# Six-layer hybrid sequence model with convolution, attention, delta-rule and feed-forward layers

A Trainium2 kernel in Tile, and a series of changes to it. Each change is traced through the code, then its result is given.

The kernel runs its layers in order over a 512-token, 1024-wide activation that is kept feature-major in 128-partition chunks. Weights arrive as units through `Stream`: the SP queue loads a raw tile, ScalarE and VectorE split it into a high and a low half, and `mm3` adds three TensorE products into one PSUM bank. In `gdn_layer` every head is a set of Python generators, and `Weave` decides in which order their instructions are written, with tokens that stand for banks and slots and with `put` and `until` for values. `projections` takes the weight units strictly one after another, one for `rates` and then one for each entry of `todo`, so the layout that `pack` writes must follow the same order. The framework derives the semaphores between engines from the reads and writes of each tile, and reuses the slots of a tag once the earlier tile has been read for the last time.

## The inputs

The reference program's inputs, by name, type and shape:

~~~text
x: float32 [1, 512, 1024]
positions: int32 [1, 512]
norm_w: float32 [4, 1024]
final_norm_w: float32 [1024]
conv_w_in: float32 [1, 1024, 4096]
conv_w_conv: float32 [1, 3, 1024]
conv_w_out: float32 [1, 1024, 1024]
fox_w_in: float32 [1, 1024, 4104]
fox_b_f: float32 [1, 8]
fox_w_out: float32 [1, 1024, 1024]
gdn_w_in: float32 [1, 1024, 4112]
gdn_w_conv: float32 [1, 4, 3072]
gdn_a_log: float32 [1, 8]
gdn_dt_bias: float32 [1, 8]
gdn_norm_w: float32 [1, 128]
gdn_w_out: float32 [1, 1024, 1024]
swa_w_in: float32 [1, 1024, 2560]
swa_sinks: float32 [1, 16]
swa_w_out: float32 [1, 1024, 1024]
mem_2: float32 [1, 256, 1024]
g_mix_2: float32 [1, 1024]
w_in_2: float32 [1, 1024, 7176]
ml_conv_w_2: float32 [1, 4, 1024]
ml_conv_b_2: float32 [1, 1024]
ml_b_i_2: float32 [1, 4]
ml_b_f_2: float32 [1, 4]
ml_g_out_2: float32 [1, 4, 128]
g_mem_2: float32 [1, 1024]
w_mem_kv_2: float32 [1, 1024, 1024]
xa_g_q_2: float32 [1, 128]
xa_g_k_2: float32 [1, 128]
w_sb_out_2: float32 [1, 512, 1024]
w_ml_out_2: float32 [1, 512, 1024]
w_xa_out_2: float32 [1, 512, 1024]
w_o_2: float32 [1, 1024, 1024]
g_ffn_2: float32 [1, 1024]
w_up_2: float32 [1, 1024, 5632]
ff_conv_w_2: float32 [1, 3, 5632]
ff_conv_b_2: float32 [1, 5632]
w_down_2: float32 [1, 2816, 1024]
~~~

## The kernel

This version passes the check below. Parts that the changes do not touch are left out, as marked.

~~~python
import math
from collections import OrderedDict
from contextlib import ExitStack, contextmanager
import numpy as np
import concourse.bass as bass
from concourse import mybir
F32 = mybir.dt.float32
F32R = mybir.dt.float32r
BF16 = mybir.dt.bfloat16
I32 = mybir.dt.int32
AF = mybir.ActivationFunctionType
ALU = mybir.AluOpType
AX = mybir.AxisListType
PSUM = bass.MemoryType.PSUM
DRAM = bass.MemoryType.DRAM
P = 128
S = 512
D = 1024
NK = 8
NT = 4
EPS = 1e-6
NEG = -1e30
NW = 3
NZ = 3
def fm_units(w, order):
    kk, n = w.shape
    u = w.reshape(kk // P, P, n // P, P).transpose(2, 1, 0, 3)
    u = u.reshape(n // P, P, kk)
    return u[np.asarray(order)]
def tm_units(w):
    kk, n = w.shape
    u = w.reshape(kk // 256, 2, P, n // 512, 512).transpose(3, 0, 2, 1, 4)
    return u.reshape(-1, P, 1024)
def small_units(w):
    kk, n = w.shape
    return w.reshape(kk // P, P, n).transpose(1, 0, 2).reshape(P, -1)
def head_rows(v):
    v = np.asarray(v)
    return np.tile(v, P // v.shape[0]).reshape(P, 1)
def cols_of(v):
    return np.asarray(v).reshape(-1, P).T
def rep_of(v):
    v = np.asarray(v).reshape(1, -1)
    return np.broadcast_to(v, (P, v.shape[1]))
def pack(inp):
    g = {k: np.asarray(v) for k, v in inp.items()}
    out = OrderedDict()
    out["xT"] = np.ascontiguousarray(g["x"][0].T).reshape(NK, P, S)
    w = g["conv_w_in"][0]
    order = [b * 8 + j for j in range(8) for b in (0, 1, 2, 3)]
    out["w0"] = np.concatenate([fm_units(w, order), fm_units(g["conv_w_out"][0], range(8))])
    w = g["fox_w_in"][0]
    order = [b * 8 + j for j in range(8) for b in (0, 1, 3)]
    out["w1"] = np.concatenate([
        tm_units(w[:, 2048:3072]), fm_units(w[:, :4096], order), fm_units(g["fox_w_out"][0], range(8))])
    out["w1f"] = small_units(w[:, 4096:])
    w = g["gdn_w_in"][0]
    order = [b * 8 + j for j in range(8) for b in ((1, 2, 0, 3) if j < 8 - NZ else (1, 2, 0))] + list(range(32 - NZ, 32))
    out["w2"] = np.concatenate([
        fm_units(w[:, :4096], order),
        fm_units(g["gdn_w_out"][0], range(8))])
    ba = np.zeros((D, 40), np.float32)
    ba[:, 0:8] = w[:, 4096:4104]
    ba[:, 32:40] = w[:, 4104:4112]
    out["w2f"] = small_units(ba)
    w = g["swa_w_in"][0]
    out["w3"] = np.concatenate([
        tm_units(w[:, 1024:1536]), tm_units(w[:, :1024]), fm_units(w[:, 1536:], range(8)),
        fm_units(g["swa_w_out"][0], range(8))])
    out["pos"] = np.ascontiguousarray(g["positions"][0].reshape(NT, P).T)
    w = g["w_mem_kv_2"][0]
    out["w4m"] = tm_units(w)
    out["memT"] = np.ascontiguousarray(g["mem_2"][0].T).reshape(NK, P, 256).transpose(1, 0, 2)
    w = g["w_in_2"][0]
    blk = lambda at, n: fm_units(w[:, at:at + n], range(n // P))
    alt = lambda a, b: np.stack([a, b], axis=1).reshape(-1, P, 1024)
    gates = blk(4104, 3072)
    out["w4"] = np.concatenate([
        blk(3592, 512),
# ... lines 80 to 132 left out
    cons = {
        "c": OrderedDict(
            ident=np.eye(P),
            ones=np.ones((P, P)),
            freq=np.tile(inv, (P, 1)),
# ... lines 138 to 168 left out
class Stream:
    def __init__(self, kb, look=NW - 1):
        self.kb, self.look = kb, look
        self.plan, self.ready, self.pos, self.done = [], [], 0, 0
        self.slot, self.unit = 0, None
    def add(self, src, n, base=0):
        for i in range(n):
            self.plan.append(src if n == 1 else src[base + i])
    def fetch(self):
# ... lines 178 to 181 left out
        raw = kb.wp.tile([P, 1024], F32, tag="raw", name=f"raw{i}", bufs=3)[:, :n]
        nc.sync.dma_start(raw, self.plan[i])
        hi = kb.wp.tile([P, 1024], F32R, tag="whi", name=f"whi{i}", bufs=NW)[:, :n]
        lo = kb.wp.tile([P, 1024], F32R, tag="wlo", name=f"wlo{i}", bufs=NW)[:, :n]
# ... lines 186 to 188 left out
    def load(self, i):
        assert i == self.done
        self.done += 1
        n = self.plan[i].shape[-1]
        raw = self.kb.wp.tile([P, 1024], F32, tag="raw", name=f"raw{i}", bufs=3)[:, :n]
        self.kb.nc.sync.dma_start(raw, self.plan[i])
        self.ready.append((raw, None))
    def upper(self, i):
        kb, (raw, _) = self.kb, self.ready[i]
        hi = kb.wp.tile([P, 1024], F32R, tag="whi", name=f"whi{i}", bufs=NW)[:, :raw.shape[1]]
        kb.nc.scalar.copy(hi, raw)
        self.ready[i] = raw, hi
    def lower(self, i):
        kb, (raw, hi) = self.kb, self.ready[i]
        lo = kb.wp.tile([P, 1024], F32R, tag="wlo", name=f"wlo{i}", bufs=NW)[:, :raw.shape[1]]
        kb.nc.vector.tensor_sub(lo, raw, hi.bitcast(F32))
        self.ready[i] = hi, lo
    def take(self):
        r = self.ready[self.pos]
        self.ready[self.pos] = None
        self.pos += 1
        return r
    def tile(self):
        if self.slot % 8 == 0:
            self.unit = self.next()
        c = slice(self.slot % 8 * P, (self.slot % 8 + 1) * P)
        self.slot += 1
        return self.unit[0][:, c], self.unit[1][:, c]
    def next(self):
        while self.done < min(self.pos + 1 + self.look, len(self.plan)):
            self.fetch()
        r = self.ready[self.pos]
        self.ready[self.pos] = None
        self.pos += 1
        return r
TPEN, FPEN = 0.4, 0.2
class Weave:
    LATENCY = {"PE": 0.25, "ACT": 0.15, "DVE": 0.12, "POOL": 0.2}
    def __init__(self, **banks):
        self.now = 0.0
        self.free_at = dict.fromkeys(self.LATENCY, 0.0)
        self.banks = {k: [0.0] * n for k, n in banks.items()}
        self.at, self.val = {}, {}
        self.chains = []
        self.busy = dict.fromkeys(self.LATENCY, 0.0)
        self.table = None
        self.loads = 0
    def begin(self, chain, rank=1, filler=False):
        c = [self.now, chain, None, rank, filler]
        self.chains.append(c)
        self.resume(c)
    def resume(self, c):
        self.now = c[0]
        c[2] = next(c[1], None)
        if c[2] is None:
            self.chains.remove(c)
    def put(self, key, val=True):
        self.at[key], self.val[key] = self.now, val
    def release(self, bank):
        self.banks[bank].append(self.now)
    def start(self, c):
        what = c[2]
        if what[0] == "until":
            return max([c[0]] + [self.at.get(k, math.inf) for k in what[1:]])
        if what[0] == "sleep":
            return c[0]
        if what[0] == "take":
            return max(c[0], min(self.banks[what[1]], default=math.inf))
        t = max(c[0], self.free_at[what[0]])
        if len(what) > 2 and what[2]:
            t = max(t, min(self.banks[what[2]], default=math.inf))
        if len(what) > 3 and what[3] != self.table:
            t += TPEN
        return t + FPEN if c[4] else t
    def run(self):
        while self.chains:
            c = min(self.chains, key=lambda c: (self.start(c), c[3]))
            t = self.start(c)
            assert t < math.inf, [(c[2], c[0]) for c in self.chains]
            what = c[2]
            if what[0] == "until":
                c[0] = t
            elif what[0] == "sleep":
                c[0] = t + what[1]
            elif what[0] == "take":
                self.banks[what[1]].remove(min(self.banks[what[1]]))
                c[0] = t
            else:
                t -= FPEN if c[4] else 0.0
                if len(what) > 2 and what[2]:
                    self.banks[what[2]].remove(min(self.banks[what[2]]))
                if len(what) > 3 and what[3] != self.table:
                    self.table = what[3]
                    self.loads += 1
                    t += 1.28 - TPEN
                end = t + what[1]
                self.free_at[what[0]] = end
                self.busy[what[0]] += what[1]
                c[0] = end + (0.0 if c[4] else self.LATENCY[what[0]])
            self.resume(c)
class KB:
    def __init__(self, ctx, tc, aps, off, coff):
        self.ctx, self.tc, self.nc, self.aps = ctx, tc, tc.nc, aps
        self.off, self.coff = off, coff
        pool = lambda *a, **k: ctx.enter_context(tc.tile_pool(*a, **k))
        self.cp = pool(name="cp", bufs=1)
        self.wp = pool(name="wp", bufs=4)
        self.ap = pool(name="ap", bufs=1)
        self.gs = pool(name="gs", bufs=2)
        self.pj = pool(name="pj", bufs=3, space=PSUM)
        self.uid = 0
        self.lp = self.sp = self.pa = self.stage = None
        self.stage = ("pa", 4)
        nc = self.nc
        a = aps["cols"]
        self.cols = self.cp.tile([P, a.shape[1]], F32, name="cols")
        nc.scalar.dma_start(self.cols, a)
        self.cons = {}
        self.load_cons("c", self.cp)
        self.ident = self.con("ident")
        self.ones = self.con("ones")
        self.nhalf = self.cp.tile([P, 16], F32, name="nhalf")
        nc.gpsimd.memset(self.nhalf, -0.5)
        self.W = Stream(self)
        self.dp = pool(name="dp", bufs=1, space=DRAM)
        self.identb = self.cp.tile([P, P], BF16, name="identb")
        nc.vector.tensor_copy(self.identb, self.ident)
    def load_cons(self, grp, pool):
        a = self.aps[grp]
        t = pool.tile([P, -(-a.shape[1] // 16) * 16], F32, name=f"cons_{grp}")[:, :a.shape[1]]
        self.nc.gpsimd.dma_start(t, a)
        self.cons[grp] = t
    def col(self, key, j=None):
        o, n = self.off[key]
        return self.cols[:, o:o + n] if j is None else self.cols[:, o + j:o + j + 1]
    def con(self, key):
        grp, o, n = self.coff[key]
        return self.cons[grp][:, o:o + n]
    def n(self, s):
        self.uid += 1
        return f"{s}{self.uid}"
    @contextmanager
    def scope(self, cons=None, banks=5):
        old = self.lp, self.sp, self.pa, self.stage
        with ExitStack() as c:
            self.stage = ("pa", banks)
            if banks:
                self.pa = c.enter_context(self.tc.tile_pool(name=self.n("pa"), bufs=banks, space=PSUM))
            self.lp = c.enter_context(self.tc.tile_pool(name=self.n("lp"), bufs=2))
            self.sp = c.enter_context(self.tc.tile_pool(name=self.n("sp"), bufs=4))
            if cons:
                self.load_cons(cons, self.lp)
            yield
        self.lp, self.sp, self.pa, self.stage = old
    def big(self, name, dt=F32, bufs=2, shape=None):
        shape = list(shape or [P, S])
        if len(shape) > 2 or shape[1] % 16 == 0:
            return self.lp.tile(shape, dt, tag=name, name=self.n(name), bufs=bufs)
        n = shape[1]
        return self.lp.tile([shape[0], -(-n // 16) * 16], dt, tag=name, name=self.n(name), bufs=bufs)[:, :n]
    def glob(self, name, dt=F32, bufs=1):
        return self.ap.tile([P, S], dt, tag=name, name=self.n(name), bufs=bufs)
    def small(self, shape, name, bufs=4, dt=F32):
        return self.sp.tile(shape, dt, tag=name, name=self.n(name), bufs=bufs)
    def acc(self, name="pj"):
        return self.pj.tile([P, S], F32, tag="pj", name=self.n(name))
    def att(self, name="pa"):
        tag, bufs = self.stage
        return self.pa.tile([P, S], F32, tag=tag, name=self.n(name), bufs=bufs)
    def mm3(self, out, a, b, start, stop):
        nc = self.nc
        (ah, al), (bh, bl) = a, b
        nc.tensor.matmul(out, ah, bh, start=start, stop=False)
        nc.tensor.matmul(out, ah, bl, start=False, stop=False)
        self.last = nc.tensor.matmul(out, al, bh, start=False, stop=stop)
    def split(self, src, name, scale=None, bufs=8, new=None):
        nc = self.nc
        new = new or self.big
        hi = new(name + "h", F32R, bufs)
        lo = new(name + "l", F32R, bufs)
        if scale is None:
            nc.scalar.copy(hi, src)
            nc.vector.tensor_sub(lo, src, hi.bitcast(F32))
        else:
            nc.scalar.activation(hi, src, AF.Copy, scale=scale)
            nc.vector.scalar_tensor_tensor(lo, src, scale, hi.bitcast(F32), ALU.mult, ALU.subtract)
        return hi, lo
    def fm(self, h, nk=NK):
        wh, wl = self.W.next()
        ps = self.acc()
        for k in range(nk):
            c = slice(k * P, (k + 1) * P)
            self.mm3(ps, (wh[:, c], wl[:, c]), h[k], k == 0, k == nk - 1)
        return ps
    def fm_tiles(self, h):
        ps = self.acc()
        for k in range(len(h)):
            self.mm3(ps, self.W.tile(), h[k], k == 0, k == len(h) - 1)
        return ps
# ... lines 388 to 400 left out
    def norm_begin(self):
        self.h, self.sq = [], None
# ... lines 403 to 414 left out
    def rstd_col(self, sq, n, scale=None, nt=NT):
# ... lines 416 to 419 left out
        m = self.gs.tile([P, NT], F32, tag="ms", name=self.n("ms"))
# ... lines 421 to 426 left out
        rc = self.gs.tile([P, 16], F32, tag="rcol", name=self.n("rcol"), bufs=3)[:, :NT]
# ... lines 428 to 439 left out
    def norm_end(self):
        self.rc = self.rstd_col(self.sq, D)
        self.rb = self.col_bcast(self.rc, "rb")
    def silu_z(self, bufs=3):
        nc = self.nc
        zps = self.fm(self.h)
        z = self.big("z", bufs=bufs)
        nc.vector.tensor_mul(z, zps, self.rb)
        nc.scalar.activation(z, z, AF.Silu)
        return z
# ... lines 450 to 458 left out
    def gate(self, y, z, col=None):
        nc = self.nc
        gg = self.big("gg", bufs=1)
        if col is None:
            nc.vector.tensor_mul(gg, y, z)
        else:
            nc.vector.scalar_tensor_tensor(gg, y, col, z, ALU.mult, ALU.mult)
        return self.split(gg, "g")
    def load_x(self, k):
        x = self.glob("x", bufs=3)
        self.nc.sync.dma_start(x, self.x[k])
        return x
    def out_proj(self, g, gain, scale=None, done={}):
        nc = self.nc
        self.norm_begin()
        new = [None] * NK
        for m in range(NK):
            x = self.load_x(m)
            if scale is not None:
                nc.vector.scalar_tensor_tensor(x, x, self.col("nwf", m), scale, ALU.mult, ALU.mult)
            ps = done[m] if m in done else self.fm_tiles(g)
            nc.vector.tensor_add(x, ps, x)
            if gain is None:
                nc.sync.dma_start(self.aps["out"][m], x)
                continue
            new[m] = self.dp.tile([P, S], F32, name=self.n("xd"), tag="xd", bufs=16)
            nc.sync.dma_start(new[m], x)
            if gain == "nwf":
                self.norm_chunk_final(x, m)
            else:
                self.norm_chunk(x, self.col(gain, m))
        self.x = new
# ... lines 491 to 517 left out
    def bcast_rows(self, rows, n, name):
        nc = self.nc
        d = self.dp.tile([n, S], F32, name=self.n(name))
        nc.gpsimd.dma_start(d, rows)
        def get(r, bufs=2):
            b = self.big(name, bufs=bufs)
            nc.sync.dma_start(b, d[r:r + 1, :].to_broadcast([P, S]))
            return b
        return get
    def small_fm(self, n, h):
        hi, lo = self.W.next()
        ps = self.acc()
        for k in range(NK):
            c = slice(k * n, (k + 1) * n)
            self.mm3(ps[:n, :], (hi[:, c], lo[:, c]), h[k], k == 0, k == NK - 1)
        return ps
    def fox_layer(self):
# ... lines 535 to 537 left out
        H = 8
# ... lines 539 to 543 left out
        def values(half):
            ps = self.tm(h)
            for t in range(NT):
                v[half][t] = self.big("v", bufs=8)
                nc.scalar.activation(v[half][t], ps[t], AF.Copy, scale=rc[:, t:t + 1])
# ... lines 549 to 605 left out
    def neg_log_sigmoid(self, x, n):
# ... lines 607 to 614 left out
        return a
    def conv_taps(self, u, key, j, n, name="y", bias=None, bufs=2):
        nc = self.nc
        y = self.big(name, bufs=bufs)
# ... lines 619 to 625 left out
    def t4(self, src, name, dst=None):
        ps = self.att(name)
        for t in range(NT):
            c = slice(t * P, (t + 1) * P)
            self.nc.tensor.transpose(ps[:, c], src[:, c], self.ident)
        return ps
    def sumsq4(self, ps, name, tmp="sqs"):
        nc = self.nc
        s = self.big(tmp, bufs=1)
        nc.scalar.activation(s, ps, AF.Square)
        r = self.small([P, NT], name)
        nc.vector.tensor_reduce(r, s.rearrange("p (t d) -> p t d", t=NT), AX.X, ALU.add)
        return r
    def rsqrt_small(self, r, scale, eps, name, n=NT):
        nc = self.nc
        m = self.small([P, n], name + "m")
        nc.vector.tensor_scalar(m, r, scale, eps, ALU.mult, ALU.add)
        o = self.small([P, n], name)
        nc.gpsimd.tensor_tensor(o, m, self.nhalf[:, :n], ALU.pow)
        return o
    def gdn_layer(self):
        nc = self.nc
        h, W = self.h, self.W
        H, NO = 8, 3
        blk = [slice(t * P, (t + 1) * P) for t in range(NT)]
        v4 = lambda a: a.rearrange("p (t d) -> p t d", t=NT)
        strict = self.con("strict").unsqueeze(1).to_broadcast([P, NT, P])
        causT = self.con("causT").unsqueeze(1).to_broadcast([P, NT, P])
        us = [self.big(f"u{i}", bufs=1, shape=[P, S + 3]) for i in range(2)]
        for u in us:
            nc.gpsimd.memset(u[:, 0:3], 0.0)
        wv = self.weave = Weave(pj=3, pa=2, pb=1, po=1, pc=1, bi=1, ui=1, w=NW - (W.done - W.pos), raw=3, u=2, z=2, heads=3, y0=3, y1=4, y2=4, d=3)
        g = [None] * H
        uq = list(us)
        def bank(tag, bufs, name):
            self.stage = (tag, bufs)
            return self.att(name)
        def t4(src, tag, bufs, name):
            self.stage = (tag, bufs)
            return self.t4(src, name)
        def norm():
            yield "sleep", 1.5
            yield "PE", 0.95, "pa"
            ps = bank("pa", 2, "ms")
            for t in range(NT):
                nc.tensor.matmul(ps[:, t:t + 1], self.sq[:, blk[t]], self.ones[:, 0:1], start=True, stop=True)
            yield "DVE", 0.15
            m = self.gs.tile([P, NT], F32, tag="ms", name=self.n("ms"))
            nc.vector.tensor_scalar(m, ps[:, :NT], 1.0 / D, EPS, ALU.mult, ALU.add)
            wv.release("pa")
            yield "POOL", 1.2
            rc = self.gs.tile([P, 16], F32, tag="rcol", name=self.n("rcol"), bufs=3)[:, :NT]
            nc.gpsimd.tensor_tensor(rc, m, self.nhalf[:, :NT], ALU.pow)
            self.rc = rc
            yield "DVE", 0.8
            dg = self.glob("sq")
            for t in range(NT):
                nc.vector.tensor_scalar_mul(dg[:, blk[t]], self.ident, rc[:, t:t + 1])
            yield "PE", 0.95, "pa"
            ps = bank("pa", 2, "bc")
            nc.tensor.matmul(ps, self.ones, dg, start=True, stop=True)
            yield "ACT", 0.6
            self.rb = self.glob("rb")
            nc.scalar.copy(self.rb, ps)
            wv.release("pa")
            wv.put("rb")
        def rates(bps):
# ... lines 693 to 699 left out
            A = slice(32, 40)
# ... lines 701 to 705 left out
            nc.scalar.preload_act_table_set("natural_log_exp_and_others")
            nc.scalar.activation(la[A], la[A], AF.Exp, scale=-1.0)
            nc.scalar.activation(la[A], la[A], AF.Ln, bias=1.0)
            ea = self.small([P, 1], "ea")
            nc.scalar.activation(ea[A], self.col("gal")[A], AF.Exp)
            yield "DVE", 4.0
            nc.vector.tensor_scalar(rows[:8], rows[:8], 0.5, 0.5, ALU.mult, ALU.add)
# ... lines 713 to 715 left out
            for t in range(NT):
                nc.vector.tensor_tensor_scan(rows[A, blk[t]], self.ones[A], lb[A, blk[t]], 0.0, ALU.mult, ALU.add)
            self.Gb = self.bcast_rows(rows[A], H, "Gb")
            wv.put("Gb")
            yield "PE", 0.35, "pa"
            gps = bank("pa", 2, "gc")
            for t in range(NT):
                nc.tensor.transpose(gps[:, t * 40:(t + 1) * 40], rows[:, blk[t]], self.ident[:40, :40])
            yield "DVE", 0.7
            gc = self.small([P, NT, 16], "cols", 1)
            gv = gps[:, :NT * 40].rearrange("p (t c) -> p t c", t=NT)
            nc.vector.tensor_copy(gc[:, :, 0:8], gv[:, :, 0:8])
            nc.vector.tensor_copy(gc[:, :, 8:16], gv[:, :, 32:40])
            wv.release("pa")
            ng = self.small([P, NT, H], "ng", 1)
            nc.vector.tensor_scalar_mul(ng, gc[:, :, 8:16], -1.0)
            nb = self.small([P, NT, H], "nb", 1)
            nc.vector.tensor_scalar_mul(nb, gc[:, :, 0:8], -1.0)
            yield "ACT", 0.2, None, "exp"
            nbe = self.small([P, NT, H], "nbe", 1)
            nc.scalar.activation(nbe, gc[:, :, 8:16], AF.Exp)
            yield "DVE", 0.15
            nc.vector.tensor_mul(nbe, nbe, nb)
            wv.put("rates", (gc, ng, nb, nbe))
        def conv_silu(ps, i, hd):
            yield "until", "rb"
            yield "take", f"y{i}"
            yield "DVE", 0.65, "u"
            u = uq.pop(0)
            nc.vector.tensor_mul(u[:, 3:], ps, self.rb)
            wv.release("pj")
            key = "gw"
            j = i * 8 + hd
            y = self.big(f"y{i}", bufs=4 if i else 3)
            yield "DVE", 0.5
            nc.vector.tensor_scalar_mul(y, u[:, 0:S], self.col(f"{key}0", j))
            for t in range(1, 4):
                yield "DVE", 0.71
                nc.vector.scalar_tensor_tensor(y, u[:, t:t + S], self.col(f"{key}{t}", j), y, ALU.mult, ALU.add)
            yield "ACT", 0.6, None, "silu"
            nc.scalar.activation(y, y, AF.Silu)
            return y, u
        def give(u):
            uq.append(u)
            wv.release("u")
        def keys(ps, hd):
            kT, u = yield from conv_silu(ps, 1, hd)
            sq = u[:, 3:]
            yield "take", "heads"
            yield "PE", 0.5, "pa"
            kps = t4(kT, "pa", 2, "kt")
# ... lines 767 to 802 left out
            X = yield from self.block_inverses(dc)
# ... lines 804 to 808 left out
            E = yield from self.unit_inverse_T(dc, X)
# ... lines 810 to 864 left out
            for t in range(NT):
                nc.scalar.activation(on[:, blk[t]], ops[:, blk[t]], AF.Copy, scale=ro[:, t:t + 1])
            wv.release("po")
            for b in ("heads", "d", "y0", "y1", "y2"):
                wv.release(b)
            yield "PE", 0.5, "pc"
            ot = t4(on, "pc", 1, "ot")
            if hd < H - NZ:
                yield "until", ("z", hd)
                yield from gated(ot, wv.val["z", hd], hd, self.col("gon"))
                wv.release("pc")
                wv.release("z")
            else:
                yield "ACT", 0.6
                o = self.big("o", bufs=NZ)
                nc.scalar.activation(o, ot, AF.Copy, scale=self.col("gon"))
                wv.release("pc")
                wv.put(("o", hd), o)
        def gated(y, z, hd, col=None):
            yield "DVE", 0.7
            gg = self.big("gg", bufs=1)
            if col is None:
                nc.vector.tensor_mul(gg, y, z)
            else:
                nc.vector.scalar_tensor_tensor(gg, y, col, z, ALU.mult, ALU.mult)
            yield "ACT", 0.6
            hi, lo = self.big("gh", F32R, 8), self.big("gl", F32R, 8)
            nc.scalar.copy(hi, gg)
            yield "DVE", 0.65
            nc.vector.tensor_sub(lo, gg, hi.bitcast(F32))
            g[hd] = hi, lo
            wv.put(("g", hd))
        def squares(ops, so, c, hd, t):
            yield "ACT", 0.4
            jk = self.small([P, P], "jk", 1)
            nc.scalar.activation(jk, ops[:, c], AF.Square, accum_out=so[:, t:t + 1])
            wv.put(("so", hd, t))
        def decays(hd):
            yield "until", "rates"
            yield "take", "d"
            gc, ng, nb, nbe = wv.val["rates"]
            G = self.Gb(hd, 3)
            dc, dT = self.big("dc", bufs=3), self.big("dT", bufs=3)
            yield "sleep", 6.0
            yield "POOL", 1.3
            nc.gpsimd.tensor_sub(v4(dc), strict, v4(G))
            yield "POOL", 1.3
            nc.gpsimd.tensor_add(v4(dT), causT, v4(G))
            yield "DVE", 0.1
            kd = self.small([P, NT], "kd")
            nc.vector.tensor_add(kd, v4(G)[:, :, P - 1], ng[:, :, hd])
            yield "ACT", 3.4, None, "exp"
            nc.scalar.activation(kd, kd, AF.Exp)
            for t in range(NT):
                nc.scalar.activation(dc[:, blk[t]], dc[:, blk[t]], AF.Exp, bias=gc[:, t, 8 + hd:9 + hd])
                nc.scalar.activation(dT[:, blk[t]], dT[:, blk[t]], AF.Exp, bias=ng[:, t, hd:hd + 1])
            nc.scalar.activation(G, G, AF.Exp)
            yield "POOL", 0.4
            eg = self.small([P, NT], "eg")
            nc.gpsimd.tensor_copy(eg, v4(G)[:, :, P - 1])
            wv.put(("d", hd), (dc, dT, kd, eg, G))
        def values(ps, hd):
            vT, u = yield from conv_silu(ps, 2, hd)
            give(u)
            yield "until", "rates"
            gc = wv.val["rates"][0]
            yield "PE", 0.5, "pa"
            vps = t4(vT, "pa", 2, "vt")
            yield "ACT", 1.2
            for t in range(NT):
                nc.scalar.activation(vT[:, blk[t]], vps[:, blk[t]], AF.Copy, scale=gc[:, t, hd:hd + 1])
            wv.release("pa")
            wv.put(("v", hd), vT)
        def queries(ps, hd):
            qT, u = yield from conv_silu(ps, 0, hd)
            sq = u[:, 3:]
            yield "ACT", 0.6
# ... lines 942 to 956 left out
            for t in range(NT):
                nc.tensor.matmul(kq[:, blk[t]], knT[:, blk[t]], qT[:, blk[t]], start=True, stop=True)
            yield "DVE", 0.65
            At = dT
# ... lines 961 to 963 left out
            nc.gpsimd.tensor_mul(qT, qT, G)
            wv.put(("q", hd), (At, qT, e2))
        def gates(ps, hd):
            yield "until", "rb"
            yield "take", "z"
            yield "DVE", 0.65
            z = self.big("z", bufs=2)
            nc.vector.tensor_mul(z, ps, self.rb)
            wv.release("pj")
            yield "ACT", 0.6, None, "silu"
            nc.scalar.activation(z, z, AF.Silu)
            wv.put(("z", hd), z)
            if hd >= H - NZ:
                yield "until", ("o", hd)
                yield from gated(wv.val["o", hd], z, hd)
                wv.release("z")
        todo = [(f, hd) for hd in range(H) for f in ((keys, values, queries, gates) if hd < H - NZ else (keys, values, queries))]
        todo += [(gates, hd) for hd in range(H - NZ, H)]
        first = W.pos
        def weights():
            for i in range(W.done, first + len(todo) + 1 + NO + 2):
                yield "take", "raw"
                W.load(i)
                wv.begin(halves(i), 1)
        def halves(i):
            yield "sleep", 4.0
            n = W.plan[i].shape[-1] / 1024
            yield "ACT", 0.1 + 0.87 * n, "w"
            W.upper(i)
            yield "DVE", 0.1 + 1.08 * n
            W.lower(i)
            wv.release("raw")
            wv.put(("w", i))
        def projections():
            for n, (f, hd) in enumerate([(rates, None)] + todo):
                i = first + n
                if i >= loaded:
                    yield "until", ("w", i)
                wh, wl = W.take()
                m = 40 if f is rates else P
                yield "take", "pj"
                ps = self.acc()
                for k in range(NK):
                    yield "PE", 0.70
                    c = slice(k * m, (k + 1) * m)
                    self.mm3(ps[:m, :], (wh[:, c], wl[:, c]), h[k], k == 0, k == NK - 1)
                wv.release("w")
                if f is rates:
                    wv.begin(rates(ps), 0)
                else:
                    if f is keys:
                        wv.begin(decays(hd), hd + 2)
                    wv.begin(f(ps, hd), hd + 2)
            for m in range(NO):
                wv.begin(outs(m, first + len(todo) + 1 + m), 21 + m, True)
        def outs(m, i):
            yield "until", ("w", i)
            wh, wl = W.take()
            yield "take", "pj"
            outp[m] = ps = self.acc()
            for k in range(H):
                yield "until", ("g", k)
                yield "PE", 0.70
                self.mm3(ps, (wh[:, blk8[k]], wl[:, blk8[k]]), g[k], k == 0, k == H - 1)
            wv.release("w")
        outp = {}
        blk8 = [slice(k * P, (k + 1) * P) for k in range(H)]
        loaded = W.done
        E = mybir.EngineType
        with self.tc.manual_schedule(engines={E.PE, E.Activation, E.DVE, E.Pool, E.SP}):
            wv.begin(weights(), 1)
            wv.begin(norm(), 0)
            wv.begin(projections(), 20, True)
            wv.run()
        self.stage = ("pa", 2)
        self.out_proj(g, "nw3", done=outp)
    def block_inverses(self, N):
        nc = self.nc
        B = 16
        v4 = lambda a: a.rearrange("p (t d) -> p t d", t=NT)
        yield "ACT", 1.0
        d1 = self.small([P, NT, 2, B], "d1", 1)
        for r in range(4):
            c = slice(32 * r, 32 * r + 32)
            nc.scalar.copy(d1[c].rearrange("p t a b -> p t (a b)"), v4(N)[c, :, c])
        yield "DVE", 0.4
        half = self.con("half").rearrange("p (a b) -> p a b", a=2).unsqueeze(1).to_broadcast([P, NT, 2, B])
        nc.vector.tensor_mul(d1, d1, half)
        d2 = self.small([P, NT, B], "d2", 2)
        nc.vector.tensor_add(d2, d1[:, :, 0], d1[:, :, 1])
        dd = self.dp.tile([P, NT * B], F32, name=self.n("dd"), tag="dd", bufs=2)
        nc.sync.dma_start(dd, d2.rearrange("p t b -> p (t b)"))
        lb = self.small([P, B, NT, B], "lb", 1)
        src = dd.rearrange("(b i) f -> b (i f)", i=B).unsqueeze(1).to_broadcast([P // B, B, B * NT * B])
        nc.sync.dma_start(lb.rearrange("p i t j -> p (i t j)"), src)
        yield "POOL", 0.4
        X = self.small([P, NT, B], "X", 2)
        nc.gpsimd.tensor_copy(X, self.con("e16").unsqueeze(1).to_broadcast([P, NT, B]))
        tmp = self.small([P, NT, B], "tmp", 1)
        yield "sleep", 9.5
        for j in range(B - 1):
            yield "DVE", 0.51
            n = B - 1 - j
            for a in (slice(0, 2), slice(2, 4)):
                nc.vector.tensor_mul(tmp[:, a, :n], lb[:, j + 1:, a, j].rearrange("p i t -> p t i"), X[:, a, j:j + 1].to_broadcast([P, 2, n]))
            for a in (slice(0, 2), slice(2, 4)):
                nc.vector.tensor_add(X[:, a, j + 1:], X[:, a, j + 1:], tmp[:, a, :n])
        return X
    def unit_inverse_T(self, N, X):
        nc, wv = self.nc, self.weave
        v4 = lambda a: a.rearrange("p (t d) -> p t d", t=NT)
        def bank(name):
            self.stage = ("pb", 1)
            return self.att(name)
        yield "POOL", 1.1
        off = self.small([P, S], "off", 1)
        nc.gpsimd.tensor_mul(v4(off), v4(N), self.con("off16").unsqueeze(1).to_broadcast([P, NT, P]))
        for s in (16, 32, 64):
            X2 = self.big("E", shape=[P, NT, P]) if s == 64 else self.small([P, NT, 2 * s], f"X{2 * s}", 1)
            if s == 16:
                yield "DVE", 0.65
                full = self.small([P, S], "Dm", 1)
                nb = P // s
                nc.vector.tensor_mul(full.rearrange("p (t b i) -> p t b i", t=NT, i=s), X.unsqueeze(2).to_broadcast([P, NT, nb, s]),
                                     self.con(f"bd{s}").rearrange("p (b i) -> p b i", i=s).unsqueeze(1).to_broadcast([P, NT, nb, s]))
                yield "PE", 0.5, "pb"
                self.stage = ("pb", 1)
                ps = self.t4(full, "Dt")
                yield "ACT", 0.6
                Dm = full
                nc.scalar.copy(Dm, ps)
                wv.release("pb")
                yield "PE", 0.95, "pb"
                zp = bank("z")
                z = self.small([P, NT * s], "zt", 1)
                for t in range(NT):
                    nc.tensor.matmul(zp[:, t * s:(t + 1) * s], off[:, t * P:(t + 1) * P], X[:, t], start=True, stop=True)
                yield "ACT", 0.25
                nc.scalar.copy(z, zp[:, :NT * s])
                wv.release("pb")
                yield "ACT", 0.3
                nc.scalar.activation(X2[:, :, :s], X, AF.Copy, scale=self.con(f"even{s}"))
                yield "PE", 0.95, "pb"
                ep = bank("e")
                for t in range(NT):
                    nc.tensor.matmul(ep[:, t * s:(t + 1) * s], Dm[:, t * P:(t + 1) * P], z[:, t * s:(t + 1) * s], start=True, stop=True)
                yield "DVE", 0.25
                ev = ep[:, :NT * s].rearrange("p (t c) -> p t c", t=NT)
                nc.vector.scalar_tensor_tensor(X2[:, :, s:], X, self.con(f"odd{s}"), ev, ALU.mult, ALU.add)
                wv.release("pb")
            else:
                yield "ACT", 0.35
# ... lines 1116 to 1142 left out
            X = X2
        return X.rearrange("p t c -> p (t c)")
    def rope_tables(self):
        nc = self.nc
        with ExitStack() as c:
            tp = c.enter_context(self.tc.tile_pool(name="rope", bufs=1))
            pi = tp.tile([P, NT], I32, name="pos_i")
            nc.gpsimd.dma_start(pi, self.aps["pos"])
            pf = tp.tile([P, NT], F32, name="pos_f")
            nc.vector.tensor_copy(pf, pi)
            ang = tp.tile([P, NT, 32], F32, name="ang")
# ... lines 1154 to 1158 left out
            for name, quarter in (("sin", 0.0), ("cos", 0.25)):
                k = tp.tile([P, NT, 32], F32, name=f"k_{name}")
                r = self.cp.tile([P, NT, 32], F32, name=f"rope_{name}")
# ... lines 1162 to 1296 left out
    def norm_chunk_final(self, x, m):
        nc = self.nc
        if m == 0:
            self.gg = self.cp.tile([P, 32], F32, name="gg_mix")[:, :NK]
# ... lines 1301 to 1310 left out
    def norm_end_final(self):
# ... lines 1312 to 1314 left out
        rc = self.gs.tile([P, 16], F32, tag="rcol", name=self.n("rcol"), bufs=3)[:, :NT]
# ... lines 1316 to 1319 left out
    def mem_split(self, pool):
        nc = self.nc
        hi, lo = pool.tile([P, NK, 256], F32R, name="mem_hi"), pool.tile([P, NK, 256], F32R, name="mem_lo")
        self.mem_sq = ss = pool.tile([P, 256], F32, name="mem_sq")
# ... lines 1324 to 1363 left out
    def xa_heads(self):
        nc = self.nc
        out = []
        with self.scope():
            for hd in range(4):
# ... lines 1369 to 1410 left out
                y = self.yp.tile([P, S], F32, tag="y", name=self.n("y"), bufs=12)
# ... lines 1412 to 1414 left out
    def ml_heads(self):
# ... lines 1416 to 1418 left out
        H = 4
        with self.scope():
            self.stage = ("s", 3)
            ps = self.small_fm(36, h)
            A, F = slice(0, 4), slice(32, 36)
# ... lines 1424 to 1439 left out
            M = self.big("M", bufs=1, shape=[4, S])
# ... lines 1441 to 1467 left out
            for hd in range(H):
# ... lines 1469 to 1526 left out
                y = self.yp.tile([P, S], F32, tag="y", name=self.n("y"), bufs=12)
# ... lines 1528 to 1530 left out
    def sb_heads(self):
# ... lines 1532 to 1534 left out
        with self.scope():
# ... lines 1536 to 1549 left out
            for p in range(4):
# ... lines 1551 to 1555 left out
                ops = self.pa.tile([P, S], F32, tag="o", name=self.n("o"), bufs=1)
                sps = [None] * NT
                for b in reversed(range(NT)):
                    w = S - b * P
                    z2 = self.pa.tile([P, 2, S], F32, tag="z", name=self.n("z"), bufs=2)
# ... lines 1561 to 1594 left out
                y = self.yp.tile([P, S], F32, tag="y", name=self.n("y"), bufs=12)
# ... lines 1596 to 1598 left out
    def mix_layer(self):
        nc = self.nc
        with self.scope("c4", banks=0):
            self.yp = self.lp
            self.xa_memory()
            with self.scope(banks=1):
                self.norm_end_final()
            ys = [None] * 3
            ys[2] = self.xa_heads()
            ys[1] = self.ml_heads()
            ys[0] = self.sb_heads()
            with self.scope(banks=0):
                ysp = [[self.split(y, f"y{i}", bufs=4) for y in yy] for i, yy in enumerate(ys)]
                mg = []
                for m in range(0, NK, 2):
                    gt = []
                    for j in range(2):
                        for b in range(3):
                            ps = self.fm(self.h)
                            t = self.big("gt", bufs=6)
                            nc.vector.tensor_mul(t, ps, self.rb)
                            nc.scalar.activation(t, t, AF.Tanh, scale=0.5)
                            gt.append(t)
                    acc = [self.yp.tile([P, S], F32, tag="y", name=self.n("acc"), bufs=12) for _ in range(2)]
                    for b in range(3):
                        for j in range(2):
                            ps = self.fm_tiles(ysp[b])
                            t = gt[3 * j + b]
                            if b == 0:
                                nc.vector.scalar_tensor_tensor(acc[j], t, 1.0, ps, ALU.add, ALU.mult)
                            else:
                                nc.vector.scalar_tensor_tensor(t, t, 1.0, ps, ALU.add, ALU.mult)
                                nc.gpsimd.tensor_add(acc[j], acc[j], t)
                    mg += acc
            with self.scope(banks=0):
                self.out_proj([self.split(a, "mg", 0.5) for a in mg], "gffn", self.rb1)
    def ffn_layer(self):
        nc = self.nc
        self.norm_end()
        us = [self.big(f"u{i}", F32, 1, [P, S + 2]) for i in range(3)]
        for u in us:
            nc.gpsimd.memset(u[:, 0:2], 0.0)
        g = []
        n = 0
        for j in range(22):
            ys = []
            for i in range(2):
                ps = self.fm(self.h)
                u = us[n % 3]
                n += 1
                nc.vector.tensor_mul(u[:, 2:], ps, self.rb)
                y = self.conv_taps(u, "ffw", i * 22 + j, 3, f"y{i}", self.col("ffb", i * 22 + j))
                ys.append(y)
            nc.scalar.activation(ys[1], ys[1], AF.Silu)
            nc.vector.tensor_mul(ys[0], ys[0], ys[1])
            g.append(self.split(ys[0], "g", bufs=22))
        self.out_proj(g, None)
def build(tc, aps, off, coff, layers=range(6)):
    with ExitStack() as ctx:
        kb = KB(ctx, tc, aps, off, coff)
        nc = tc.nc
        W = kb.W
# ... lines 1661 to 1677 left out
        for i in range(4):
            if i in layers:
                if i == 3:
                    kb.mp = ctx.enter_context(tc.tile_pool(name="mp", bufs=1))
# ... lines 1682 to 1685 left out
        if 4 in layers:
            if 3 not in layers:
                kb.mp = ctx.enter_context(tc.tile_pool(name="mp", bufs=1))
# ... lines 1689 to 1696 left out
def kernel(**inputs):
# ... lines 1698 to 1703 left out
    for k, v in arrays.items():
        aps[k] = nc.dram_tensor(f"in_{k}_dram", v.shape, mybir.dt.from_np(v.dtype), kind="ExternalInput").ap()
    aps["out"] = nc.dram_tensor("out_0_dram", (NK, P, S), F32, kind="ExternalOutput").ap()
# ... lines 1707 to 1712 left out
~~~

## The check

Each version is built for the chip and then run in the instruction-level simulator with its race detector on. The run must end, and the outputs must be finite and agree with the reference within bounds. A version can fail by a data race (a PSUM bank conflict among them), a semaphore race, a deadlock, NaN or inf, wrong values, a read of memory that it has not written, or a refusal by the build. The simulator fills memory that was never written with NaN and refuses most reads of bytes that still belong to an earlier tile. Tile gives a tile its slot at its first write; tiles of one tag take their slots in the order in which the code first writes them, while other ready work may be reordered; a deadlock over slots is found when the kernel is built.

## Change 1, to the kernel above

~~~diff
--- before.py
+++ after.py
@@ -21,7 +21,6 @@
 EPS = 1e-6
 NEG = -1e30
 NW = 3
-NZ = 3
 def fm_units(w, order):
     kk, n = w.shape
     u = w.reshape(kk // P, P, n // P, P).transpose(2, 1, 0, 3)
@@ -55,7 +54,7 @@
         tm_units(w[:, 2048:3072]), fm_units(w[:, :4096], order), fm_units(g["fox_w_out"][0], range(8))])
     out["w1f"] = small_units(w[:, 4096:])
     w = g["gdn_w_in"][0]
-    order = [b * 8 + j for j in range(8) for b in ((1, 2, 0, 3) if j < 8 - NZ else (1, 2, 0))] + list(range(32 - NZ, 32))
+    order = [b * 8 + j for j in range(8) for b in ((1, 2, 0, 3) if j < 6 else (1, 2, 0))] + [30, 31]
     out["w2"] = np.concatenate([
         fm_units(w[:, :4096], order),
         fm_units(g["gdn_w_out"][0], range(8))])
@@ -221,7 +220,7 @@
         self.ready[self.pos] = None
         self.pos += 1
         return r
-TPEN, FPEN = 0.4, 0.2
+TPEN, FPEN = 0.4, 0.3
 class Weave:
     LATENCY = {"PE": 0.25, "ACT": 0.15, "DVE": 0.12, "POOL": 0.2}
     def __init__(self, **banks):
@@ -262,7 +261,7 @@
         return t + FPEN if c[4] else t
     def run(self):
         while self.chains:
-            c = min(self.chains, key=lambda c: (self.start(c), c[3]))
+            c = min(self.chains, key=lambda c: (self.start(c) if c[2][0] in ("until", "sleep", "take") else max(self.start(c), self.free_at[c[2][0]]), c[3]))
             t = self.start(c)
             assert t < math.inf, [(c[2], c[0]) for c in self.chains]
             what = c[2]
@@ -646,7 +645,7 @@
     def gdn_layer(self):
         nc = self.nc
         h, W = self.h, self.W
-        H, NO = 8, 3
+        H, NZ, NO = 8, 3, 3
         blk = [slice(t * P, (t + 1) * P) for t in range(NT)]
         v4 = lambda a: a.rearrange("p (t d) -> p t d", t=NT)
         strict = self.con("strict").unsqueeze(1).to_broadcast([P, NT, P])
@@ -654,7 +653,7 @@
         us = [self.big(f"u{i}", bufs=1, shape=[P, S + 3]) for i in range(2)]
         for u in us:
             nc.gpsimd.memset(u[:, 0:3], 0.0)
-        wv = self.weave = Weave(pj=3, pa=2, pb=1, po=1, pc=1, bi=1, ui=1, w=NW - (W.done - W.pos), raw=3, u=2, z=2, heads=3, y0=3, y1=4, y2=4, d=3)
+        wv = self.weave = Weave(pj=3, pa=2, pb=1, po=1, pc=1, bi=1, ui=1, w=NW - (W.done - W.pos), raw=3, u=2, z=2, heads=3, y0=3, y1=3, y2=3, d=3)
         g = [None] * H
         uq = list(us)
         def bank(tag, bufs, name):
@@ -722,18 +721,16 @@
             for t in range(NT):
                 nc.tensor.transpose(gps[:, t * 40:(t + 1) * 40], rows[:, blk[t]], self.ident[:40, :40])
             yield "DVE", 0.7
-            gc = self.small([P, NT, 16], "cols", 1)
-            gv = gps[:, :NT * 40].rearrange("p (t c) -> p t c", t=NT)
-            nc.vector.tensor_copy(gc[:, :, 0:8], gv[:, :, 0:8])
-            nc.vector.tensor_copy(gc[:, :, 8:16], gv[:, :, 32:40])
+            gc = self.small([P, NT, 40], "cols", 1)
+            nc.vector.tensor_copy(gc, gps[:, :NT * 40].rearrange("p (t c) -> p t c", t=NT))
             wv.release("pa")
             ng = self.small([P, NT, H], "ng", 1)
-            nc.vector.tensor_scalar_mul(ng, gc[:, :, 8:16], -1.0)
+            nc.vector.tensor_scalar_mul(ng, gc[:, :, 32:40], -1.0)
             nb = self.small([P, NT, H], "nb", 1)
             nc.vector.tensor_scalar_mul(nb, gc[:, :, 0:8], -1.0)
             yield "ACT", 0.2, None, "exp"
             nbe = self.small([P, NT, H], "nbe", 1)
-            nc.scalar.activation(nbe, gc[:, :, 8:16], AF.Exp)
+            nc.scalar.activation(nbe, gc[:, :, 32:40], AF.Exp)
             yield "DVE", 0.15
             nc.vector.tensor_mul(nbe, nbe, nb)
             wv.put("rates", (gc, ng, nb, nbe))
@@ -746,7 +743,7 @@
             wv.release("pj")
             key = "gw"
             j = i * 8 + hd
-            y = self.big(f"y{i}", bufs=4 if i else 3)
+            y = self.big(f"y{i}", bufs=3)
             yield "DVE", 0.5
             nc.vector.tensor_scalar_mul(y, u[:, 0:S], self.col(f"{key}0", j))
             for t in range(1, 4):
@@ -905,7 +902,7 @@
             gc, ng, nb, nbe = wv.val["rates"]
             G = self.Gb(hd, 3)
             dc, dT = self.big("dc", bufs=3), self.big("dT", bufs=3)
-            yield "sleep", 6.0
+            yield "sleep", 2.5
             yield "POOL", 1.3
             nc.gpsimd.tensor_sub(v4(dc), strict, v4(G))
             yield "POOL", 1.3
@@ -916,7 +913,7 @@
             yield "ACT", 3.4, None, "exp"
             nc.scalar.activation(kd, kd, AF.Exp)
             for t in range(NT):
-                nc.scalar.activation(dc[:, blk[t]], dc[:, blk[t]], AF.Exp, bias=gc[:, t, 8 + hd:9 + hd])
+                nc.scalar.activation(dc[:, blk[t]], dc[:, blk[t]], AF.Exp, bias=gc[:, t, 32 + hd:33 + hd])
                 nc.scalar.activation(dT[:, blk[t]], dT[:, blk[t]], AF.Exp, bias=ng[:, t, hd:hd + 1])
             nc.scalar.activation(G, G, AF.Exp)
             yield "POOL", 0.4
@@ -1035,6 +1032,7 @@
             wv.begin(norm(), 0)
             wv.begin(projections(), 20, True)
             wv.run()
+        print("weave: gdn", round(wv.now, 1), {k: round(v, 1) for k, v in wv.busy.items()})
         self.stage = ("pa", 2)
         self.out_proj(g, "nw3", done=outp)
     def block_inverses(self, N):
@@ -1059,8 +1057,8 @@
         yield "POOL", 0.4
         X = self.small([P, NT, B], "X", 2)
         nc.gpsimd.tensor_copy(X, self.con("e16").unsqueeze(1).to_broadcast([P, NT, B]))
-        tmp = self.small([P, NT, B], "tmp", 1)
-        yield "sleep", 9.5
+        tmp = self.small([P, NT, B], "tmp", 2)
+        yield "sleep", 5.0
         for j in range(B - 1):
             yield "DVE", 0.51
             n = B - 1 - j
~~~

The change writes a fixed weight order into `pack`, makes `NZ` a local 3 in `gdn_layer`, widens `gc` to 40 columns, cuts `y1` and `y2` to three slots, and retunes the scheduling constants. Two things are to be checked: whether the unit order of `w2` equals the order in which `todo` takes units, and whether every reader of `gc` indexes the 40-column layout.

In `w2`, block `b * 8 + j` belongs to head j, with b = 0 for queries, 1 for keys, 2 for values and 3 for gates. The new `order` lists four blocks for each of heads 0 to 5, three for heads 6 and 7, then 30 and 31. `todo`, with the local `NZ` of 3, places gates inline only while `hd < H - NZ`, so for heads 0 to 4. `W.take()` advances by one unit per entry and looks nothing up. Entries 0 to 22 agree. Entry 23 is `(keys, 6)`, but unit 23 is block 29, the gates of head 5. From there each entry gets the block meant for the one before: values of head 6 get block 14, and so on to gates of head 5, which get block 7. The lists meet again at 30.

`gc` now holds all 40 transposed columns. `ng` and `nbe` read `32:40`, `nb` reads `0:8`, `decays` reads `32 + hd`, and `values` reads `hd`. These printed readers fit the layout.

Heads 6 and 7 and the gate of head 5 are computed from other weights, so the output is wrong.

Verdict: it gives wrong values.

Result: the version gave wrong values.

~~~text
output 0 (1, 512, 1024): relative error 1.009e+00 (under 2e-2 is asked for); farthest at (0, 263, 962): -216.30767822265625 for 485.134033203125
~~~

## Change 2, to the kernel above

~~~diff
--- before.py
+++ after.py
@@ -21,7 +21,7 @@
 EPS = 1e-6
 NEG = -1e30
 NW = 3
-NZ = 3
+NZ = 5
 def fm_units(w, order):
     kk, n = w.shape
     u = w.reshape(kk // P, P, n // P, P).transpose(2, 1, 0, 3)
@@ -55,7 +55,7 @@
         tm_units(w[:, 2048:3072]), fm_units(w[:, :4096], order), fm_units(g["fox_w_out"][0], range(8))])
     out["w1f"] = small_units(w[:, 4096:])
     w = g["gdn_w_in"][0]
-    order = [b * 8 + j for j in range(8) for b in ((1, 2, 0, 3) if j < 8 - NZ else (1, 2, 0))] + list(range(32 - NZ, 32))
+    order = [b * 8 + j for j in range(8) for b in ((1, 2, 0, 3) if j < 6 else (1, 2, 0))] + [30, 31]
     out["w2"] = np.concatenate([
         fm_units(w[:, :4096], order),
         fm_units(g["gdn_w_out"][0], range(8))])
@@ -221,7 +221,7 @@
         self.ready[self.pos] = None
         self.pos += 1
         return r
-TPEN, FPEN = 0.4, 0.2
+TPEN, FPEN = 0.4, 0.3
 class Weave:
     LATENCY = {"PE": 0.25, "ACT": 0.15, "DVE": 0.12, "POOL": 0.2}
     def __init__(self, **banks):
@@ -262,7 +262,7 @@
         return t + FPEN if c[4] else t
     def run(self):
         while self.chains:
-            c = min(self.chains, key=lambda c: (self.start(c), c[3]))
+            c = min(self.chains, key=lambda c: (self.start(c) if c[2][0] in ("until", "sleep", "take") else max(self.start(c), self.free_at[c[2][0]]), c[3]))
             t = self.start(c)
             assert t < math.inf, [(c[2], c[0]) for c in self.chains]
             what = c[2]
@@ -646,7 +646,7 @@
     def gdn_layer(self):
         nc = self.nc
         h, W = self.h, self.W
-        H, NO = 8, 3
+        H, NZ, NO = 8, 4, 3
         blk = [slice(t * P, (t + 1) * P) for t in range(NT)]
         v4 = lambda a: a.rearrange("p (t d) -> p t d", t=NT)
         strict = self.con("strict").unsqueeze(1).to_broadcast([P, NT, P])
@@ -654,7 +654,7 @@
         us = [self.big(f"u{i}", bufs=1, shape=[P, S + 3]) for i in range(2)]
         for u in us:
             nc.gpsimd.memset(u[:, 0:3], 0.0)
-        wv = self.weave = Weave(pj=3, pa=2, pb=1, po=1, pc=1, bi=1, ui=1, w=NW - (W.done - W.pos), raw=3, u=2, z=2, heads=3, y0=3, y1=4, y2=4, d=3)
+        wv = self.weave = Weave(pj=3, pa=2, pb=1, po=1, pc=1, bi=1, ui=1, w=NW - (W.done - W.pos), raw=3, u=2, z=2, heads=3, y0=3, y1=3, y2=3, d=3)
         g = [None] * H
         uq = list(us)
         def bank(tag, bufs, name):
@@ -722,18 +722,16 @@
             for t in range(NT):
                 nc.tensor.transpose(gps[:, t * 40:(t + 1) * 40], rows[:, blk[t]], self.ident[:40, :40])
             yield "DVE", 0.7
-            gc = self.small([P, NT, 16], "cols", 1)
-            gv = gps[:, :NT * 40].rearrange("p (t c) -> p t c", t=NT)
-            nc.vector.tensor_copy(gc[:, :, 0:8], gv[:, :, 0:8])
-            nc.vector.tensor_copy(gc[:, :, 8:16], gv[:, :, 32:40])
+            gc = self.small([P, NT, 40], "cols", 1)
+            nc.vector.tensor_copy(gc, gps[:, :NT * 40].rearrange("p (t c) -> p t c", t=NT))
             wv.release("pa")
             ng = self.small([P, NT, H], "ng", 1)
-            nc.vector.tensor_scalar_mul(ng, gc[:, :, 8:16], -1.0)
+            nc.vector.tensor_scalar_mul(ng, gc[:, :, 32:40], -1.0)
             nb = self.small([P, NT, H], "nb", 1)
             nc.vector.tensor_scalar_mul(nb, gc[:, :, 0:8], -1.0)
             yield "ACT", 0.2, None, "exp"
             nbe = self.small([P, NT, H], "nbe", 1)
-            nc.scalar.activation(nbe, gc[:, :, 8:16], AF.Exp)
+            nc.scalar.activation(nbe, gc[:, :, 32:40], AF.Exp)
             yield "DVE", 0.15
             nc.vector.tensor_mul(nbe, nbe, nb)
             wv.put("rates", (gc, ng, nb, nbe))
@@ -746,7 +744,7 @@
             wv.release("pj")
             key = "gw"
             j = i * 8 + hd
-            y = self.big(f"y{i}", bufs=4 if i else 3)
+            y = self.big(f"y{i}", bufs=3)
             yield "DVE", 0.5
             nc.vector.tensor_scalar_mul(y, u[:, 0:S], self.col(f"{key}0", j))
             for t in range(1, 4):
@@ -905,7 +903,7 @@
             gc, ng, nb, nbe = wv.val["rates"]
             G = self.Gb(hd, 3)
             dc, dT = self.big("dc", bufs=3), self.big("dT", bufs=3)
-            yield "sleep", 6.0
+            yield "sleep", 2.5
             yield "POOL", 1.3
             nc.gpsimd.tensor_sub(v4(dc), strict, v4(G))
             yield "POOL", 1.3
@@ -916,7 +914,7 @@
             yield "ACT", 3.4, None, "exp"
             nc.scalar.activation(kd, kd, AF.Exp)
             for t in range(NT):
-                nc.scalar.activation(dc[:, blk[t]], dc[:, blk[t]], AF.Exp, bias=gc[:, t, 8 + hd:9 + hd])
+                nc.scalar.activation(dc[:, blk[t]], dc[:, blk[t]], AF.Exp, bias=gc[:, t, 32 + hd:33 + hd])
                 nc.scalar.activation(dT[:, blk[t]], dT[:, blk[t]], AF.Exp, bias=ng[:, t, hd:hd + 1])
             nc.scalar.activation(G, G, AF.Exp)
             yield "POOL", 0.4
@@ -1035,6 +1033,7 @@
             wv.begin(norm(), 0)
             wv.begin(projections(), 20, True)
             wv.run()
+        print("weave: gdn", round(wv.now, 1), {k: round(v, 1) for k, v in wv.busy.items()})
         self.stage = ("pa", 2)
         self.out_proj(g, "nw3", done=outp)
     def block_inverses(self, N):
@@ -1059,8 +1058,8 @@
         yield "POOL", 0.4
         X = self.small([P, NT, B], "X", 2)
         nc.gpsimd.tensor_copy(X, self.con("e16").unsqueeze(1).to_broadcast([P, NT, B]))
-        tmp = self.small([P, NT, B], "tmp", 1)
-        yield "sleep", 9.5
+        tmp = self.small([P, NT, B], "tmp", 2)
+        yield "sleep", 5.0
         for j in range(B - 1):
             yield "DVE", 0.51
             n = B - 1 - j
~~~

The change sets the module `NZ` to 5 and a local `NZ` to 4, fixes the `w2` order in `pack`, widens `gc`, trims the `y1` and `y2` slots, and retunes the weave. Two things are to be checked: whether the `y1` and `y2` token counts equal their slots and let every chain finish, and whether `todo` takes `w2` units in the order `pack` lays them.

`Weave` is given `y0=3, y1=3, y2=3`, and `self.big(f"y{i}", bufs=3)` gives each tag three slots. `conv_silu` takes the token before it allocates the tile, and the loop over `("heads", "d", "y0", "y1", "y2")` returns one of each at a head's end. Keys, values and queries of a fourth head can sit on all three `pj` banks meanwhile. An earlier inline head still finishes, because its gates unit comes directly after its queries, and a deferred head writes `o` without waiting for `z`. The tokens hold.

The local `NZ` of 4 shadows the module's 5, and the new `order` uses neither. `todo` has gates inline for heads 0 to 3; `order` has them inline for heads 0 to 5. Entries 0 to 18 agree. Entry 19 is `(keys, 5)`, and unit 19 is block 28, the gates of head 4. Entry 20, values of head 5, gets block 13, its keys; entry 24, queries of head 6, gets block 14, its keys. Only entries 30 and 31 match again.

Heads 5, 6 and 7 and the gates of heads 4 and 5 use the wrong weight blocks, so the output is wrong.

Verdict: it gives wrong values.

Result: the version gave wrong values.

~~~text
output 0 (1, 512, 1024): relative error 1.062e+00 (under 2e-2 is asked for); farthest at (0, 25, 112): 375.94256591796875 for -358.03692626953125
~~~

## Change 3, to the kernel above

~~~diff
--- before.py
+++ after.py
@@ -21,7 +21,7 @@
 EPS = 1e-6
 NEG = -1e30
 NW = 3
-NZ = 3
+NZ = 5
 def fm_units(w, order):
     kk, n = w.shape
     u = w.reshape(kk // P, P, n // P, P).transpose(2, 1, 0, 3)
@@ -221,7 +221,7 @@
         self.ready[self.pos] = None
         self.pos += 1
         return r
-TPEN, FPEN = 0.4, 0.2
+TPEN, FPEN = 0.8, 0.2
 class Weave:
     LATENCY = {"PE": 0.25, "ACT": 0.15, "DVE": 0.12, "POOL": 0.2}
     def __init__(self, **banks):
@@ -262,7 +262,7 @@
         return t + FPEN if c[4] else t
     def run(self):
         while self.chains:
-            c = min(self.chains, key=lambda c: (self.start(c), c[3]))
+            c = min(self.chains, key=lambda c: (self.start(c) if c[2][0] in ("until", "sleep", "take") else max(self.start(c), self.free_at[c[2][0]]), c[3]))
             t = self.start(c)
             assert t < math.inf, [(c[2], c[0]) for c in self.chains]
             what = c[2]
@@ -654,7 +654,7 @@
         us = [self.big(f"u{i}", bufs=1, shape=[P, S + 3]) for i in range(2)]
         for u in us:
             nc.gpsimd.memset(u[:, 0:3], 0.0)
-        wv = self.weave = Weave(pj=3, pa=2, pb=1, po=1, pc=1, bi=1, ui=1, w=NW - (W.done - W.pos), raw=3, u=2, z=2, heads=3, y0=3, y1=4, y2=4, d=3)
+        wv = self.weave = Weave(pj=3, pa=2, pb=1, po=1, pc=1, bi=1, ui=1, w=NW - (W.done - W.pos), raw=3, u=2, z=2, heads=3, y0=3, y1=3, y2=3, d=3)
         g = [None] * H
         uq = list(us)
         def bank(tag, bufs, name):
@@ -746,7 +746,7 @@
             wv.release("pj")
             key = "gw"
             j = i * 8 + hd
-            y = self.big(f"y{i}", bufs=4 if i else 3)
+            y = self.big(f"y{i}", bufs=3)
             yield "DVE", 0.5
             nc.vector.tensor_scalar_mul(y, u[:, 0:S], self.col(f"{key}0", j))
             for t in range(1, 4):
~~~

The change raises `NZ` to 5, so five heads defer their gates, cuts `y1` and `y2` from four slots to three, and alters `TPEN` and the selection key in `run`. Two things are to be checked: whether `pack` and `todo` still agree on the unit order for the new `NZ`, and whether three `y1` and `y2` slots match their tokens and let every chain finish.

`pack` tests `j < 8 - NZ` and `todo` tests `hd < H - NZ`, both with the module's 5 and with H at 8. Heads 0 to 2 give four units each in the order keys, values, queries, gates, and heads 3 to 7 give three, 27 in all. `list(range(32 - NZ, 32))` adds blocks 27 to 31, the gates of heads 3 to 7, in the order in which `todo` appends them. `o` has `bufs=NZ`, one slot for each deferred head. Its two extra slots of 2 KiB equal the two that `y1` and `y2` give up.

Three `y1` and three `y2` tokens stand for `bufs=3`. `heads`, `d` and `y0` already count three, and all five return together at a head's end. An inline head's gates precede the next head's keys, and a deferred head needs no `z` to finish, so each head ends and returns its tokens. `outs` begins after the last projection.

In `run`, `start` already contains `free_at`, so the new key chooses the same chain. `TPEN` cancels in `1.28 - TPEN` and moves only the order. `until` and `take` still wait for their `put` and `release`.

Verdict: it passes the check.

Result: the version passed the check.

## Change 4, on top of change 3

~~~diff
--- before.py
+++ after.py
@@ -55,7 +55,7 @@
         tm_units(w[:, 2048:3072]), fm_units(w[:, :4096], order), fm_units(g["fox_w_out"][0], range(8))])
     out["w1f"] = small_units(w[:, 4096:])
     w = g["gdn_w_in"][0]
-    order = [b * 8 + j for j in range(8) for b in ((1, 2, 0, 3) if j < 8 - NZ else (1, 2, 0))] + list(range(32 - NZ, 32))
+    order = [b * 8 + j for j in range(8) for b in ((1, 2, 0, 3) if j < 6 else (1, 2, 0))] + [30, 31]
     out["w2"] = np.concatenate([
         fm_units(w[:, :4096], order),
         fm_units(g["gdn_w_out"][0], range(8))])
@@ -221,7 +221,7 @@
         self.ready[self.pos] = None
         self.pos += 1
         return r
-TPEN, FPEN = 0.8, 0.2
+TPEN, FPEN = 0.4, 0.3
 class Weave:
     LATENCY = {"PE": 0.25, "ACT": 0.15, "DVE": 0.12, "POOL": 0.2}
     def __init__(self, **banks):
~~~

The change replaces the `NZ`-dependent `w2` order in `pack` with a fixed list and sets `TPEN` and `FPEN` to 0.4 and 0.3. Two things are to be checked: whether `Weave.run` still issues every chain's step after what it waits for under the new penalties, and whether the fixed order gives each entry of `todo` the weight unit of its own function and head.

`start` returns infinity for an `until` whose key was never put and for a step whose bank list is empty, and `run` asserts that the chosen time is finite. A chain therefore resumes only after the `put` or `release` that it waits for has been written. `TPEN` enters `start` and leaves through `1.28 - TPEN`; `FPEN` is added for a filler and subtracted again. The new penalties change which ready chain goes first, and no dependence. This place holds.

`NZ` is 5 in the version it starts from, so `todo` has gates inline for heads 0 to 2 and appends those of heads 3 to 7. The fixed `order` has gates inline for heads 0 to 5 and appends only blocks 30 and 31. Entries 0 to 14 agree. Entry 15 is `(keys, 4)`, and unit 15 is block 27, the gates of head 3. Entry 16, values of head 4, gets block 12, its keys; entry 27, gates of head 3, gets block 15, keys of head 7. Both lists have 32 units, so no count fails.

`W.take()` hands out units by position alone, so heads 4 to 7 and the gates of heads 3 to 5 come out wrong.

Verdict: it gives wrong values.

Result: the version gave wrong values.

~~~text
output 0 (1, 512, 1024): relative error 1.123e+00 (under 2e-2 is asked for); farthest at (0, 360, 657): -309.5262451171875 for 445.5239562988281
~~~
